# A change to a kernel

A Trainium2 kernel in Tile for eight cores. Each change is traced through the code before it is run; then its result is given, and at the end why.

## The inputs

From the reference program:

~~~python
D_MODEL = 1024
BATCH = 1
SEQ = 128
DEPTH = 2
DEC_BATCH = 1
DEC_SEQ = 1024
PAST_LEN = 256
GRID_W = 64
N_MIXERS = 2
N_GLA_LAYERS = (DEPTH + N_MIXERS - 1) // N_MIXERS
N_FNET_LAYERS = DEPTH // N_MIXERS
GLA_HEADS = 4
GLA_QK = D_MODEL // 2
GLA_V = D_MODEL
GLA_DK = GLA_QK // GLA_HEADS
GLA_DV = GLA_V // GLA_HEADS
GATE_RANK = 16
GATE_TAU = 16.0
CHUNK = 64
GLA_IN = 2 * GLA_QK + 2 * GLA_V + 2 * GATE_RANK
FNET_GROUPS = 4
FNET_GW = D_MODEL // FNET_GROUPS
FFN_DIM = 2816
CONV_W = 3
EPS = 1e-6
kernel_name = "hybrid_gla_fnet_diffusion_step"
_drawn_inputs = setup_float32
def setup_float32(seed: int = 0) -> dict:
    key = jax.random.key(0)
    ks = jax.random.split(key, 24)
    f32 = jnp.float32
    nrm = lambda k, shape, s: jax.random.normal(k, shape, f32) * s
    D = D_MODEL
    return {
        'x_prompt': nrm(ks[0], (BATCH, SEQ, D), 1.0),
        'x_sample': nrm(ks[1], (DEC_BATCH, DEC_SEQ, D), 1.0),
        'state_gla': nrm(ks[2], (DEC_BATCH, N_GLA_LAYERS, 2, GLA_HEADS, GLA_DK, GLA_DV), 0.5),
        'c': nrm(ks[3], (DEC_BATCH, D), 1.0),
        'c_ctx': nrm(ks[4], (D,), 1.0),
        'norm_mix_g': 1.0 + nrm(ks[5], (DEPTH, D), 0.02),
        'norm_ffn_g': 1.0 + nrm(ks[6], (DEPTH, D), 0.02),
        'w_mod': nrm(ks[7], (DEPTH, D, 6 * D), 0.5 * D ** -0.5),
        'b_mod': nrm(ks[8], (DEPTH, 6 * D), 0.02),
        'gla_w_in': nrm(ks[9], (N_GLA_LAYERS, D, GLA_IN), D ** -0.5),
        'gla_w_g2': nrm(ks[10], (N_GLA_LAYERS, 2, GATE_RANK, GLA_QK), GATE_RANK ** -0.5),
        'gla_b_g': nrm(ks[11], (N_GLA_LAYERS, 2, GLA_QK), 0.1),
        'gla_norm_g': 1.0 + nrm(ks[12], (N_GLA_LAYERS, GLA_DV), 0.02),
        'gla_w_o': nrm(ks[13], (N_GLA_LAYERS, GLA_V, D), GLA_V ** -0.5),
        'fnet_w_in': nrm(ks[14], (N_FNET_LAYERS, D, D), D ** -0.5),
        'fnet_w_o': nrm(ks[15], (N_FNET_LAYERS, D, D), D ** -0.5),
        'ffn_w_up': nrm(ks[16], (DEPTH, D, 2 * FFN_DIM), D ** -0.5),
        'ffn_conv_w': nrm(ks[17], (DEPTH, CONV_W, FFN_DIM), CONV_W ** -0.5),
        'ffn_conv_b': nrm(ks[18], (DEPTH, FFN_DIM), 0.02),
        'ffn_w_down': nrm(ks[19], (DEPTH, FFN_DIM, D), FFN_DIM ** -0.5),
        'final_norm_g': 1.0 + nrm(ks[20], (D,), 0.02),
    }
def setup_float32(seed=0):
    import zlib
    import numpy as np
    out = dict(_drawn_inputs(seed))
    spreads = {}
    factors = {'state_gla': 8.0,
     'norm_ffn_g': 7.225,
     'gla_norm_g': 8.0,
     'ffn_conv_b': 8.0,
     'final_norm_g': 2.946}
    for name, (base, spread) in spreads.items():
        noise = np.random.default_rng([zlib.crc32(name.encode()), seed]).standard_normal(out[name].shape)
        drawn = base * np.exp(spread * noise) if base else spread * noise
        out[name] = __import__('jax').numpy.asarray(drawn.astype(out[name].dtype))
    for name, factor in factors.items():
        out[name] = (out[name] * factor).astype(out[name].dtype)
    return out
def setup_inputs():
    return {k: jnp.asarray(v).astype(jnp.bfloat16) for k, v in setup_float32(0).items()}
~~~

## The kernel

This version passes the check below. Parts that the changes do not touch are left out, as marked.

~~~python
import numpy as np
import ml_dtypes
from concourse import bass, mybir
BF = mybir.dt.bfloat16
F32 = mybir.dt.float32
OP = mybir.AluOpType
AF = mybir.ActivationFunctionType
AX = mybir.AxisListType
ALL = [list(range(8))]
C8 = ("core_a", "core_b", "hbm")
T = 144
FB = [(0, 128), (128, 128), (256, 96)]
def input_shard_spec():
    return {
        "x_prompt": (None, C8, None),
        "x_sample": (None, C8, None),
        "state_gla": (None, None, None, ("core_a", "core_b"), None, "hbm"),
        "c": (None, C8),
        "c_ctx": (C8,),
        "w_mod": (None, C8, None),
        "ffn_conv_w": (None, None, C8),
        "ffn_conv_b": (None, C8),
        "ffn_w_down": (None, C8, None),
    }
def _tables():
    p = np.arange(128)
    ident = np.eye(128)
# ... lines 28 to 31 left out
    sb = ((p[:, None] >= np.arange(16)[None, :]) & (p[:, None] < 16)).astype(np.float64)
# ... lines 33 to 41 left out
    small = np.concatenate([ident, ones, mf, mb, sf, sb, ccp, scp, cx, sx], axis=1)
# ... lines 43 to 45 left out
    for par in range(2):
        a2 = 2 * np.pi * ((t[:, None] * (2 * m + par)[None, :]) % 1024) / 1024
        for cs, fn in enumerate((np.cos, np.sin)):
            big[:, :, par, cs, :] = (fn(a2) / 32).reshape(4, 128, 512).transpose(1, 0, 2)
    return small.astype(ml_dtypes.bfloat16), big.reshape(128, 8192).astype(ml_dtypes.bfloat16)
def kernel(tc, ins, outs):
    nc = tc.nc
    V, S, P, G = nc.vector, nc.scalar, nc.tensor, nc.gpsimd
# ... lines 54 to 59 left out
    with tc.sbuf_pool(name="sb", bufs=1) as sp, tc.psum_pool(name="ps", bufs=8) as pp, \
            tc.manual_schedule(engines={ET.PE, ET.Activation, ET.DVE, ET.SP}):
        def sb(shape, dt=BF, name=None, tag=None, bufs=1):
            return sp.tile(shape, dt, name=name, tag=tag or name, bufs=bufs)
        def ps(dt=F32):
            return pp.tile([128, 512 if dt == F32 else 1024], dt, name="ps", tag="ps")
        def ld(out, in_, eng=None, after=None):
            i = (eng or nc.sync).dma_start(out=out, in_=in_)
# ... lines 68 to 73 stand in the diff
                inc = cc.remote_dma_broadcast_einops(dst, src, remote_sem=recv, **{kind: pat})
                cc.wait_inc(recv, inc, acquire=[dst])
        def a2a(dst, src):
            coll(dst, src, "R p S f -> S p R f", "rearrange")
        def ag(dst, src):
            coll(dst, src, "R p f -> S p R f", "repeat")
        def TT(o, a, b, op):
            return V.tensor_tensor(o, a, b, op)
        NLE = "natural_log_exp_and_others"
# ... lines 83 to 93 stand in the diff
        wr = sb([128, 8, 1024], BF, "wr")
        wo = sb([128, 8, 1024], BF, "wo")
        w2 = sb([33, 1024], BF, "w2", tag="A")
        s0 = sb([128, 2, 128], BF, "s0")
# ... lines 98 to 105 stand in the diff
        ld(craw[:, 1:2], ins["c_ctx"][:].rearrange("(p a) -> p a", a=1), nc.scalar)
        ld(wm0[:, 0:2048], ins["w_mod"][0, :, 0:2048])
        ld(xl[:], ins["x_sample"][0])
        ld(cst[:, 0:544], small_d[:, 0:544])
        ld(xc[:], ins["x_prompt"][0], nc.scalar)
        S.preload_act_table_set(SIL)
        ld(vrows[0:96, :], ins["b_mod"][:, :].rearrange("l (b q) -> (l b) q", q=128), nc.scalar)
        ld(vrows[96:112, :], ins["norm_mix_g"][:, :].rearrange("l (b q) -> (l b) q", q=128))
        ld(vrows[112:128, :], ins["norm_ffn_g"][:, :].rearrange("l (b q) -> (l b) q", q=128))
        ld(w2[0:16, 0:512], ins["gla_w_g2"][0, 0])
        ld(w2[16:32, 512:1024], ins["gla_w_g2"][0, 1])
        ld(w2[32:33, :], ins["gla_b_g"][0:1].rearrange("a z k -> a (z k)"))
        ld(wqk[:, :, 1024:1056], wiv[:, :, 3072:3104])
        ident = cst[:, 0:128]
# ... lines 120 to 124 left out
        cxT = cst[:, 1568:1696]
        sxT = cst[:, 1696:1824]
        sc = sb([128, 2], BF, "sc")
        S.activation(sc[:], craw[:], AF.Silu)
        S.preload_act_table_set(NLE)
        MOD = sb([128, 96, 2], F32, "MOD")
# ... lines 131 to 137 stand in the diff
                P.matmul(p[:, (b - b0) * 2:(b - b0) * 2 + 2], w[:, (b % 48) * 128 - cs:(b % 48) * 128 + 128 - cs], sc[:], start=True, stop=True)
            return V.tensor_copy(mp[:, b0:b1, :].rearrange("p a b -> p (a b)"), p[:, 0:(b1 - b0) * 2])
        def mods_ag(b0, b1):
            n = (b1 - b0) * 2
            ag(mall[:, :, 0:n], mp[:, b0:b1, :].rearrange("p a b -> p (a b)"))
        def mods_sum(b0, b1):
            n = (b1 - b0) * 2
            mv = MOD[:, b0:b1, :].rearrange("p a b -> p (a b)")
            V.tensor_reduce(mv, mall[:, :, 0:n].rearrange("p r f -> p f r"), AX.X, OP.add)
# ... lines 147 to 176 stand in the diff
                P.matmul(p[:, 0:w], ones, sqv[:, k, :], start=(k == 0), stop=(k == 7))
            S.activation(out, p[:, 0:w], AF.Ln, bias=epst[:], scale=1.0 / n)
            S.activation(out, out, AF.Exp, scale=-0.5)
        def gain(l, j, goff):
            g = sb([128, 8, 2], F32, f"G{l}{j}")
            b0 = l * 48 + (j + 1) * 8
# ... lines 183 to 198 stand in the diff
                for i in range(group):
                    for k in range(8):
                        P.matmul(p[:, i * wd:(i + 1) * wd], w[:, k, c0 + (b + i) * 128:c0 + (b + i + 1) * 128], rhs(k), start=(k == 0), stop=(k == 7))
                evict(b, p)
# ... lines 203 to 209 stand in the diff
        gl_ = sb([128, 8 * T], F32, "gl_", tag="yrA")
        PP = sb([128, 2, 4 * T + 1], F32, "PP", tag="u")
        V.memset(PP[:, 0, 0:1], 0.0)
        V.memset(PP[:, 1, 0:1], 0.0)
        for z in range(2):
            for i0 in (0, 2):
                p = ps()
                for i in range(2):
                    s = z * 4 + i0 + i
                    P.matmul(p[:, i * T:(i + 1) * T], w2[:, s * 128:(s + 1) * 128], glr[:], start=True, stop=True)
                c0, c1 = (z * 4 + i0) * T, (z * 4 + i0 + 2) * T
                S.activation(gl_[:, c0:c1], p[:, 0:2 * T], AF.Abs)
                V.tensor_scalar(gm[:, c0:c1], p[:, 0:2 * T], 0.0, None, OP.min)
# ... lines 223 to 239 stand in the diff
        D1, D2, Dd, Dl = DD1[:, 0], DD1[:, 1], DD2[:, 0], DD2[:, 1]
        Dc1 = sb([128, 8, 16], F32, "Dc1")
        Dc2 = sb([128, 8, 16], F32, "Dc2")
        dec = sb([128, 8, 2], F32, "dec")
        EAB = sb([128, 4, 8, 128], BF, "EAB", tag="yrB")
        E1, E2, Ep, Em = EAB[:, 0], EAB[:, 1], EAB[:, 2], EAB[:, 3]
# ... lines 246 to 248 left out
        QS = sb([128, 8, 128], BF, "QS", tag="act", bufs=3)
# ... lines 250 to 253 left out
        r16 = 1.0 / 16
        PSz = [PP[:, z, 0:576].rearrange("p (s t) -> p s t", t=T) for z in range(2)]
        PIz = [PP[:, z, 1:577].rearrange("p (s t) -> p s t", t=T) for z in range(2)]
        bc = lambda ap, n: ap.to_broadcast([128, 4, n])
        zsl = [slice(0, 4), slice(4, 8)]
# ... lines 259 to 264 stand in the diff
            V.tensor_tensor_scan(PP[:, z, 1:577], gm[:, zc], gl_[:, zc], 0.0, OP.add, OP.subtract)
            if z == 0:
                TT(D2[:, zs, :], X[:, :, 0:128], bc(PI_[:, :, 127:128], 128), OP.subtract)
# ... lines 268 to 278 stand in the diff
        M_(KS[:, 0:4, :], kl, E2[:, 0:4, :])
        M_(KSC[:, 0:4, :], kc, Ec2[:, 0:4, :])
        M_(KS[:, 4:8, :], kl, E1[:, 4:8, :])
# ... lines 282 to 345 stand in the diff
        S.activation(El[:, :, 64:128], Dl[:, :, 64:128], AF.Exp, scale=r16)
        S.activation(E1[:, 0:4, :], D1[:, 0:4, :], AF.Exp, scale=r16)
# ... lines 348 to 357 stand in the diff
        M_(KD[:, z0, :], kl, Em[:, z0, :])
        M_(KD[:, z1, :], kl, Ep[:, z1, :])
        M_(XL[:, z0, 0:64], kl[:, :, 0:64], El[:, z0, 0:64])
        M_(XL[:, z0, 64:128], ql[:, :, 64:128], El[:, z0, 64:128])
        M_(XL[:, z1, 0:64], ql[:, :, 0:64], El[:, z1, 0:64])
# ... lines 363 to 372 left out
        for z in range(2):
            p = ps()
            p1 = ps()
            for h in range(4):
                s = 4 * z + h
                P.matmul(p[:, h * 128:(h + 1) * 128], KD[:, s, :], QD[:, s, :], start=True, stop=True)
            for h in range(4):
                s = 4 * z + h
                P.matmul(p1[:, h * 64:(h + 1) * 64], XL[:, s, :], XL[:, s, 64:128] if z == 0 else XL[:, s, 0:64], start=True, stop=True)
            TT(A[:, 4 * z:4 * z + 4, :], p[:].rearrange("p (h t) -> p h t", h=4), mask[z].unsqueeze(1).to_broadcast([128, 4, 128]), OP.mult)
            pv = p1[:, 0:256].rearrange("p (h t) -> p h t", h=4)
            if z == 0:
                S.copy(A[0:64, 0:4, 64:128], pv[0:64])
            else:
                S.copy(A[64:128, 4:8, 0:64], pv[64:128])
        p = ps()
        for s in range(8):
# ... lines 390 to 429 stand in the diff
        S.copy(SsC[:, :, 0:128], Sh[2][:, 0:8, :])
        S.copy(SsC[:, :, 128:256], Sh[3][:, 1:9, :])
# ... lines 432 to 441 stand in the diff
        xg2 = sb([128, 8, T], F32, "xg2", tag="xg")
        HALF = ((0, 64), (64, 80))
        def o_half(hf):
            c0, w = HALF[hf]
            banks = []
            for b0 in ((0,) if hf == 0 else (0, 4)):
                nb = 8 if hf == 0 else 4
                p = ps()
                for bi in range(nb):
# ... lines 451 to 453 left out
                    for z in range(2):
                        P.matmul(p[:, lo:lo + 64], vt[:, blk * 128:(blk + 1) * 128], A[:, 4 * z + h, c0:c0 + 64], start=(z == 0), stop=False)
                    for z in range(2):
                        P.matmul(p[:, lo:lo + 64], SaL[:, blk, z * 128:(z + 1) * 128], QS[:, 4 * z + h, c0:c0 + 64], start=False, stop=(z == 1))
                    if hf == 1:
                        for z in range(2):
                            P.matmul(p[:, lo + 64:lo + 80], vct[:, blk * 128:(blk + 1) * 128], Ac[:, 4 * z + h, :], start=(z == 0), stop=False)
                        for z in range(2):
                            P.matmul(p[:, lo + 64:lo + 80], SaC[:, blk, z * 128:(z + 1) * 128], QC[:, 4 * z + h, :], start=False, stop=(z == 1))
                pv = p[:, 0:nb * w].rearrange("p (b t) -> p b t", b=nb)
                S.activation(osq[:, b0:b0 + nb, c0:c0 + w], pv, AF.Square)
                banks.append((b0, nb, pv))
            p = ps()
            orstd = sb([128, 4, 80], F32, "orstd")
            for h in range(4):
                for a in range(2):
                    P.matmul(p[:, h * w:(h + 1) * w], ones, osq[:, 2 * h + a, c0:c0 + w], start=(a == 0), stop=(a == 1))
            rv = orstd[:, :, 0:w]
            S.activation(rv, p[:, 0:4 * w].rearrange("p (h t) -> p h t", h=4), AF.Ln, bias=epst[:], scale=1.0 / 256)
            S.activation(rv, rv, AF.Exp, scale=-0.5)
            ot = sb([128, 8, 80], F32, "ot", tag="tmp")
            for b0, nb, pv in banks:
                for a in range(2):
                    TT(ot[:, b0 + a:b0 + nb:2, 0:w], pv[:, a:nb:2, :], orstd[:, b0 // 2:(b0 + nb) // 2, 0:w], OP.mult)
            TT(og[:, :, c0:c0 + w], ot[:, :, 0:w], RS[:, :, c0:c0 + w], OP.mult)
        def gadd(hf, d0, nd, pv, l, j):
# ... lines 480 to 482 left out
            TT(tmp[:, 0:nd, 0:64], pv[:, :, 0:64], gt[:, :, 0:1].to_broadcast([128, nd, 64]), OP.mult)
            if hf == 1:
                TT(tmp[:, 0:nd, 64:80], pv[:, :, 64:80], gt[:, :, 1:2].to_broadcast([128, nd, 16]), OP.mult)
            xv = xT[:, d0:d0 + nd, c0:c0 + w]
            TT(xv, tmp[:, 0:nd, 0:w], xv, OP.add)
            S.activation(sq[:, d0:d0 + nd, c0:c0 + w], xv, AF.Square)
        def proj_half(hf, w_, src, evict):
            c0, w = HALF[hf]
            for d0 in ((0,) if hf == 0 else (0, 4)):
                nd = 8 if hf == 0 else 4
                p = ps()
                for i in range(nd):
                    for k in range(8):
                        P.matmul(p[:, i * w:(i + 1) * w], w_[:, k, (d0 + i) * 128:(d0 + i + 1) * 128], src[:, k, c0:c0 + w] if src.shape[2] == T else src[:, k, :], start=(k == 0), stop=(k == 7))
                evict(d0, nd, p[:, 0:nd * w].rearrange("p (d t) -> p d t", d=nd))
        def scaled(hf, out, g, op=OP.mult):
            pass
        def norm_half(hf, gb, dst):
            c0, w = HALF[hf]
            g, bb = gb
            xgv = xg2[:, :, c0:c0 + w]
            TT(xgv[:, :, 0:64], xT[:, :, c0:c0 + 64], g[:, :, 0:1].to_broadcast([128, 8, 64]), OP.mult)
            if hf == 1:
                TT(xgv[:, :, 64:80], xT[:, :, 128:144], g[:, :, 1:2].to_broadcast([128, 8, 16]), OP.mult)
            rs = sb([128, T], F32, "rstd", bufs=2)
            rstd_of(sq[:, :, c0:c0 + w], w, rs[:, 0:w])
            TT(xgv, xgv, rs[:, 0:w].unsqueeze(1).to_broadcast([128, 8, w]), OP.mult)
            TT(dst[:, :, 0:64], xgv[:, :, 0:64], bb[:, :, 0:1].to_broadcast([128, 8, 64]), OP.add)
            if hf == 1:
                TT(dst[:, :, 64:80], xgv[:, :, 64:80], bb[:, :, 1:2].to_broadcast([128, 8, 16]), OP.add)
        hbuf = {}
        def hhalf(hf):
            return sb([128, 8, HALF[hf][1]], BF, f"h{'AB'[hf]}", tag=("vct", "hB")[hf])
        def ffn_in(hf, l, gb):
# ... lines 517 to 520 left out
            ag(H[:], f2(hh[:]))
            return H[:].rearrange("p r (k t) -> p r k t", k=8)
        o_half(0)
        proj_half(0, wo, og, lambda d0, nd, pv: gadd(0, d0, nd, pv, 0, 2))
        o_half(1)
        gb = {}
        def load_up(l):
            wu = sb([128, 8, 2, 352], BF, f"wu{l}", tag="wu")
            src = ins["ffn_w_up"][l].rearrange("(k p) n -> p k n", p=128)
            ld(wu[:, :, 0, :], src[:, :, bass.ds(pid * 352, 352)])
            ld(wu[:, :, 1, :], src[:, :, bass.ds(pid * 352 + 2816, 352)])
            return wu
        def load_down(l):
            wd = sb([128, 3, 1024], BF, f"wd{l}", tag="wd")
# ... lines 535 to 545 stand in the diff
        HB0 = ffn_in(1, 0, gb0)
# ... lines 547 to 556 stand in the diff
                    for k in range(8):
                        lw = wu[:, k, w, o:o + n]
                        if hf == 0:
                            P.matmul(bk[0][0:n, :], lw, H[:, :, k, :], start=(k == 0), stop=(k == 7))
                        else:
# ... lines 562 to 567 stand in the diff
                for i, pa in enumerate(pr[0]):
                    nr = 8 if hf == 0 else 4
                    src = pa[0:n, 0:nr * wt].rearrange("p (r t) -> p r t", t=wt)[:, :, 0:64]
                    dst = act[0:n, i * 4:i * 4 + nr, :]
                    S.activation(dst, src, AF.Identity, bias=cbv, scale=cwv(1))
                    V.scalar_tensor_tensor(dst[:, :, 1:64], src[:, :, 0:63], cwv(0), dst[:, :, 1:64], OP.mult, OP.add)
                    V.scalar_tensor_tensor(dst[:, :, 0:63], src[:, :, 1:64], cwv(2), dst[:, :, 0:63], OP.mult, OP.add)
                if hf == 1:
                    cb = sb([128, 130], F32, "cb")
                    actc = sb([128, 128], F32, "actc", tag="Dc1")
                    V.memset(cb[:, 0:130:129], 0.0)
                    for i, pa in enumerate(pr[0]):
                        S.copy(cb[0:n, 1 + 64 * i:65 + 64 * i].rearrange("p (r t) -> p r t", t=16), pa[0:n, 0:320].rearrange("p (r t) -> p r t", t=80)[:, :, 64:80])
                    S.activation(actc[0:n], cb[0:n, 1:129], AF.Identity, bias=cbv, scale=cwv(1))
                    V.scalar_tensor_tensor(actc[0:n], cb[0:n, 0:128], cwv(0), actc[0:n], OP.mult, OP.add)
                    V.scalar_tensor_tensor(actc[0:n], cb[0:n, 2:130], cwv(2), actc[0:n], OP.mult, OP.add)
# ... lines 584 to 586 left out
                for i, pg in enumerate(pr[1]):
                    nr = 8 if hf == 0 else 4
                    TT(u[0:n, b, i * 4:i * 4 + nr, :], sa[0:n, i * 4:i * 4 + nr, 0:wt], pg[0:n, 0:nr * wt].rearrange("p (r t) -> p r t", t=wt), OP.mult)
        def down_d(hf, wd, u, d, ys, dd, ei):
            wt = HALF[hf][1]
            for i in ((0,) if hf == 0 else (0, 1)):
                nr = 8 if hf == 0 else 4
                p = ps()
                for b, (o, n) in enumerate(FB):
                    P.matmul(p[:, 0:nr * wt], wd[0:n, b, d * 128:(d + 1) * 128], u[0:n, b, 4 * i:4 * i + nr, :].rearrange("p r t -> p (r t)"), start=(b == 0), stop=(b == 2))
                e = (S.copy if (ei + i) % 2 else V.tensor_copy)
                e(ys[:, 4 * i:4 * i + nr, dd * wt:(dd + 1) * wt], p[:, 0:nr * wt].rearrange("p (r t) -> p r t", t=wt))
        def sum_piece(hf, yr, d0, l):
            wt = HALF[hf][1]
            p = ps()
            for r in range(8):
                P.matmul(p[:, 0:4 * wt], ident, yr[:, r, :], start=(r == 0), stop=(r == 7))
            gadd(hf, d0, 4, p[:, 0:4 * wt].rearrange("p (d t) -> p d t", d=4), l, 5)
        def ffn(l, wu, wd, HA, HB, mid_up, mid_down, next_half):
# ... lines 606 to 608 left out
            up_half(0, l, wu, HA, uA)
            mid_up()
            up_half(1, l, wu, HB, uB)
            mid_down()
            Y = []
            for hf in range(2):
# ... lines 615 to 618 left out
                Y.append((YS, YR))
            (YSA, YRA), (YSB, YRB) = Y
            for d in range(8):
                down_d(0, wd, uA, d, YSA[:, d // 4], d % 4, d)
                if d % 4 == 3:
                    a2a(YRA[:, d // 4], YSA[:, d // 4])
            S.preload_act_table_set(NLE)
            for d in range(8):
                down_d(1, wd, uB, d, YSB[:, d // 4], d % 4, d)
                if d % 4 == 3:
                    a2a(YRB[:, d // 4], YSB[:, d // 4])
# ... lines 630 to 635 left out
                sum_piece(1, YRB[:, i], 4 * i, l)
            next_half(1)
        fw = sb([128, 8, 1024], BF, "fw", tag="wqk")
        fo = sb([128, 8, 1024], BF, "fo", tag="wo")
        tab = sb([128, 4, 2, 2, 512], BF, "tab", tag="wv")
# ... lines 641 to 650 stand in the diff
            ag(fall[:], fin[:])
            for z in range(2):
                for h in range(4):
                    ld(outs[2][0, 0, z, h].rearrange("k (a d) -> k a d", a=2), fall[:, 2 * h:2 * h + 2, z * 128:(z + 1) * 128])
# ... lines 655 to 663 stand in the diff
        us = {}
        ur = sb([128, 8, T], BF, "ur", tag="og")
        def fnet_in(hf):
            hh = hhalf(hf)
            norm_half(hf, st["gb"], hh)
            c0, w = HALF[hf]
            u_ = sb([128, 8, w], BF, f"us{hf}", tag=("h", "orstd")[hf])
            proj_half(hf, fw, hh, lambda d0, nd, pv: S.copy(u_[:, d0:d0 + nd, :], pv))
            a2a(ur[:, :, c0:c0 + w], u_[:])
        ffn(0, wu0, wd0, HA0, HB0, mid_up0, mid_down0, fnet_in)
        wd1 = load_down(1)
        wu1 = st["wu"]
        uc = sb([128, 128], BF, "uc", tag="QC")
        V.tensor_copy(uc[:].rearrange("p (r t) -> p r t", t=16), ur[:, :, 128:144])
        pt = ps(BF)
        for r in range(8):
            P.transpose(pt[:, r * 128:(r + 1) * 128], ur[:, r, 0:128], ident)
        pt2 = ps(BF)
        P.transpose(pt2[:, 0:128], uc[:], ident)
# ... lines 683 to 685 left out
        S.copy(uhi[:], pt[:, 512:1024])
        TT(uab[:, 0, :], pt[:, 0:512], uhi[:], OP.add)
        TT(uab[:, 1, :], pt[:, 0:512], uhi[:], OP.subtract)
        S.copy(uct[:], pt2[:, 0:128])
        VS0 = sb([128, 8, 2, 64], BF, "VS0", tag="ysA")
        VS1 = sb([128, 8, 2, 80], BF, "VS1", tag="ysB")
        VR0 = sb([128, 8, 2, 64], BF, "VR0", tag="yrA")
        VR1 = sb([128, 8, 2, 80], BF, "VR1", tag="yrB")
        for cs_ in range(2):
            p = ps()
            P.matmul(p[:, 0:128], uct[:], (cxT, sxT)[cs_], start=True, stop=True)
            V.tensor_copy(VS1[:, :, cs_, 64:80], p[:, 0:128].rearrange("p (r t) -> p r t", t=16))
        f3 = lambda ap: ap.rearrange("p r a t -> p r (a t)")
        for par, VS, VR in ((0, VS0, VR0), (1, VS1, VR1)):
            for cs_ in range(2):
                p = ps()
                for t in range(4):
                    P.matmul(p[:], uab[:, par, t * 128:(t + 1) * 128], tab[:, t, par, cs_, :], start=(t == 0), stop=(t == 3))
                (V.tensor_copy if cs_ else S.copy)(VS[:, :, cs_, 0:64], p[:].rearrange("p (r t) -> p r t", t=64))
            a2a(f3(VR[:]), f3(VS[:]))
        fT = sb([128, 8, T], BF, "fT", tag="RS")
        for par, VR in ((0, VR0), (1, VR1)):
            w = 64 if par == 0 else 80
            for g0 in ((0,) if par == 0 else (0, 2)):
                ng = 4 if par == 0 else 2
                p = ps()
                for gi in range(ng):
                    for o in range(2):
                        n = 0
                        for tb, cs_ in ((ccT, 0), (scT, 1)):
                            for c in range(2):
                                P.matmul(p[:, (gi * 2 + o) * w:(gi * 2 + o + 1) * w], tb[:, c, o * 128:(o + 1) * 128], VR[:, 2 * (g0 + gi) + c, cs_, :], start=(n == 0), stop=(n == 3))
                                n += 1
                pv = p[:, 0:2 * ng * w].rearrange("p (b t) -> p b t", t=w)
                (S.copy if par == 0 or g0 else V.tensor_copy)(fT[:, 2 * g0:2 * g0 + 2 * ng, par:128:2], pv[:, :, 0:64])
                if par:
                    S.copy(fT[:, 2 * g0:2 * g0 + 2 * ng, 128:144], pv[:, :, 64:80])
# ... lines 723 to 727 left out
        def final(hf):
            c0, w = HALF[hf]
            yT = sb([128, 8, w], BF, f"yT{hf}", tag=("vct", "hB")[hf])
            xgv = xg2[:, :, c0:c0 + w]
            TT(xgv, xT[:, :, c0:c0 + w], BM2[:, 0:8].unsqueeze(2).to_broadcast([128, 8, w]), OP.mult)
            rs = sb([128, T], F32, "rstd", bufs=2)
            rstd_of(sq[:, :, c0:c0 + w], w, rs[:, 0:w])
            TT(yT[:], xgv, rs[:, 0:w].unsqueeze(1).to_broadcast([128, 8, w]), OP.mult)
            pt = ps(BF)
            for k in range(8):
                P.transpose(pt[0:w, k * 128:(k + 1) * 128], yT[:, k, :], ident)
            yl = sb([80, 1024], BF, f"yl{hf}", tag="og" if hf == 0 else "RS")
            S.copy(yl[0:w, 0:512], pt[0:w, 0:512])
            V.tensor_copy(yl[0:w, 512:1024], pt[0:w, 512:1024])
            ya = sb([w, 8, 1024], BF, f"ya{hf}", tag="wv" if hf == 0 else "wqk")
# ... lines 743 to 748 left out
~~~

## The check

Each version is built for the chip and then run in the instruction-level simulator with its race detector on. The run must end, and the outputs must be finite and agree with the reference within bounds. A version can fail by a data race, a semaphore race, a deadlock, NaN or inf, wrong values, a read of memory that it has not written, or a refusal by the build. The simulator fills memory that was never written with NaN and refuses most reads of bytes that still belong to an earlier tile. Tile gives a tile its slot at its first write; tiles of one tag take their slots in the order in which the code first writes them, while other ready work may be reordered; a deadlock over slots is found when the kernel is built.

## Change 1, to the kernel above

~~~diff
--- before.py
+++ after.py
@@ -68,6 +68,11 @@
             if after is not None:
                 tc.add_manual_dep(i.ins, after.ins.name, SYNC)
             return i
+        chain = []
+        def ldc(out, in_, n=3):
+            i = ld(out, in_, after=chain[-n] if len(chain) >= n else None)
+            chain.append(i)
+            return i
         def coll(dst, src, pat, kind):
             with tc.collective(replica_groups=ALL, shared_outs=[dst], sems=1) as cc:
                 (recv,) = cc.sems
@@ -83,11 +88,11 @@
         SIL = "silu_and_others"
         cst = sb([128, small_np.shape[1]], BF, "cst")
         xl = sb([128, 1024], BF, "xl", tag="act", bufs=3)
-        xc = sb([16, 1024], BF, "xc", tag="vct")
+        xc = sb([16, 1024], BF, "xc", tag="og")
         craw = sb([128, 2], BF, "craw")
         vrows = sb([128, 128], BF, "vrows")
-        vrows2 = sb([32, 128], BF, "vrows2")
-        cw_rows = sb([18, 128], BF, "cw_rows")
+        vrows2 = sb([10, 128], BF, "vrows2")
+        cwr = sb([8, 352], BF, "cwr")
         wm0 = sb([128, 6144], BF, "wm0")
         wqk = sb([128, 8, 1056], BF, "wqk")
         wv = sb([128, 8, 1024], BF, "wv")
@@ -98,8 +103,13 @@
         epst = sb([128, 1], F32, "epst")
         V.memset(epst[:], 1e-6)
         V.memset(w2[:], 0.0)
-        V.memset(vrows2[:], 0.0)
-        V.memset(cw_rows[:], 0.0)
+        G1 = sb([128, 5632], BF, "G1", tag="wu")
+        vct = sb([128, 1024], BF, "vct")
+        ksct = G1[:, 3200:4224].rearrange("p (a t) -> p a t", a=8)
+        G.memset(ksct, 0.0)
+        G.memset(vct[:], 0.0)
+        ssq = sb([128, 2], F32, "ssq")
+        V.memset(ssq[:], 1.0)
         wiv = ins["gla_w_in"][0].rearrange("(k p) n -> p k n", p=128)
         wov = ins["gla_w_o"][0].rearrange("(k p) n -> p k n", p=128)
         ld(craw[:, 0:1], ins["c"][0].rearrange("(p a) -> p a", a=1), nc.scalar)
@@ -131,7 +141,7 @@
         BM = sb([128, 128], F32, "BM")
         BM2 = sb([128, 64], F32, "BM2")
         mp = sb([128, 96, 2], F32, "mp")
-        mall = sb([128, 8, 96], F32, "mall")
+        mall = sb([128, 8, 112], F32, "mall")
         def mods_part(b0, b1, w, cs):
             p = ps()
             for b in range(b0, b1):
@@ -147,30 +157,47 @@
             TT(MOD[:, b0:b1, :], MOD[:, b0:b1, :], BM[:, b0:b1].unsqueeze(2).to_broadcast([128, b1 - b0, 2]), OP.add)
         ev = mods_part(0, 16, wm0, 0)
         mods_ag(0, 16)
-        for o in (512, 768):
-            ld(wqk[:, :, o:o + 256], wiv[:, :, o:o + 256], after=ev)
+        ld(wqk[:, :, 512:768], wiv[:, :, 512:768], after=ev)
+        ldc(wqk[:, :, 768:1024], wiv[:, :, 768:1024])
         for o in (0, 256, 512, 768):
-            ld(wv[:, :, o:o + 256], wiv[:, :, 1024 + o:1280 + o])
+            ldc(wv[:, :, o:o + 256], wiv[:, :, 1024 + o:1280 + o])
         for o in (0, 256):
-            ld(wqk[:, :, o:o + 256], wiv[:, :, o:o + 256])
-        for o in (0, 256):
-            ld(wr[:, :, o:o + 256], wiv[:, :, 2048 + o:2304 + o])
+            ldc(wqk[:, :, o:o + 256], wiv[:, :, o:o + 256])
+        ldc(s0[:], ins["state_gla"][0, 0, :, 0].rearrange("z k d -> k z d"))
+        for o in (0, 256, 512, 768):
+            ldc(wr[:, :, o:o + 256], wiv[:, :, 2048 + o:2304 + o])
+        ld(vrows2[0:8, :], ins["final_norm_g"][:].rearrange("(b q) -> b q", q=128))
+        ld(vrows2[8:10, :], ins["gla_norm_g"][0].rearrange("(b q) -> b q", q=128))
+        ld(cwr[0:6, :], ins["ffn_conv_w"][:, :, :].rearrange("l t n -> (l t) n"))
+        ld(cwr[6:8, :], ins["ffn_conv_b"][:, :])
+        ldc(wm0[:, 2048:5120], ins["w_mod"][0, :, 2048:5120])
+        for o in (0, 256, 512, 768):
+            ldc(wo[:, :, o:o + 256], wov[:, :, o:o + 256])
         xT = sb([128, 8, T], F32, "xT")
         sq = sb([128, 8, T], BF, "sq")
-        pt = ps(BF)
+        rs0 = sb([128, 2], F32, "rs0")
+        sqf = sq[:].rearrange("p k t -> p (k t)")
+        S.activation(sqf[:, 0:1024], xl[:], AF.Square, accum_out=ssq[:, 0:1])
+        S.activation(sqf[0:16, 0:1024], xc[:], AF.Square, accum_out=ssq[0:16, 1:2])
+        S.activation(rs0[:], ssq[:], AF.Ln, bias=epst[:], scale=1.0 / 1024)
+        S.activation(rs0[:], rs0[:], AF.Exp, scale=-0.5)
+        xnl = sb([128, 1024], BF, "xnl", tag="act", bufs=3)
+        xnc = sb([16, 1024], BF, "xnc", tag="RS")
+        V.tensor_scalar(xnl[:], xl[:], rs0[:, 0:1], None, OP.mult)
+        V.tensor_scalar(xnc[:], xc[:], rs0[0:16, 1:2], None, OP.mult)
+        pn0, pn1, pnc = ps(BF), ps(BF), ps(BF)
         for k in range(8):
-            P.transpose(pt[:, k * 128:(k + 1) * 128], xl[:, k * 128:(k + 1) * 128], ident)
-        pt2 = ps(BF)
+            P.transpose((pn0, pn1)[k // 4][:, (k % 4) * 128:(k % 4 + 1) * 128], xnl[:, k * 128:(k + 1) * 128], ident)
         for k in range(8):
-            P.transpose(pt2[:, k * 16:(k + 1) * 16], xc[:, k * 128:(k + 1) * 128], ident[0:16, 0:16])
-        ptv, pt2v = pt[:].rearrange("p (k t) -> p k t", k=8), pt2[:, 0:128].rearrange("p (k t) -> p k t", k=8)
-        S.activation(sq[:, :, 0:128], ptv, AF.Square)
-        S.activation(sq[:, :, 128:144], pt2v, AF.Square)
-        V.tensor_copy(xT[:, :, 0:128], ptv)
-        V.tensor_copy(xT[:, :, 128:144], pt2v)
+            P.transpose(pnc[:, k * 16:(k + 1) * 16], xnc[:, k * 128:(k + 1) * 128], ident[0:16, 0:16])
         pt = ps(BF)
         P.transpose(pt[:, 0:128], vrows[:], ident)
         V.tensor_copy(BM[:], pt[:, 0:128])
+        px, pxc = ps(BF), ps(BF)
+        for k in range(8):
+            P.transpose(px[:, k * 128:(k + 1) * 128], xl[:, k * 128:(k + 1) * 128], ident)
+        for k in range(8):
+            P.transpose(pxc[:, k * 16:(k + 1) * 16], xc[:, k * 128:(k + 1) * 128], ident[0:16, 0:16])
         def rstd_of(sqv, w, out, n=1024.0):
             p = ps()
             for k in range(8):
@@ -183,16 +210,15 @@
             V.scalar_tensor_tensor(g[:], MOD[:, b0:b0 + 8, :], 1.0, BM[:, goff:goff + 8].unsqueeze(2).to_broadcast([128, 8, 2]), OP.add, OP.mult)
             b1 = l * 48 + j * 8
             return g, MOD[:, b1:b1 + 8, :]
-        rstd = sb([128, T], F32, "rstd", bufs=2)
-        rstd_of(sq, T, rstd[:])
-        xg = sb([128, 8, T], F32, "xg")
-        TT(xg[:], xT[:], rstd[:].unsqueeze(1).to_broadcast([128, 8, T]), OP.mult)
         mods_sum(0, 16)
         g, bb = gain(0, 0, 96)
         hT = sb([128, 8, T], BF, "h")
-        for k in range(8):
-            V.tensor_scalar(hT[:, k, 0:128], xg[:, k, 0:128], g[:, k, 0:1], bb[:, k, 0:1], OP.mult, OP.add)
-            S.activation(hT[:, k, 128:144], xg[:, k, 128:144], AF.Identity, bias=bb[:, k, 1:2], scale=g[:, k, 1:2])
+        for k in range(4):
+            V.tensor_scalar(hT[:, k, 0:128], pn0[:, k * 128:(k + 1) * 128], g[:, k, 0:1], bb[:, k, 0:1], OP.mult, OP.add)
+            S.activation(hT[:, 4 + k, 0:128], pn1[:, k * 128:(k + 1) * 128], AF.Identity, bias=bb[:, 4 + k, 0:1], scale=g[:, 4 + k, 0:1])
+        hct = sb([128, 8, 16], F32, "hct", tag="Dc1")
+        TT(hct[:], pnc[:, 0:128].rearrange("p (k t) -> p k t", k=8), g[:, :, 1:2].to_broadcast([128, 8, 16]), OP.mult)
+        TT(hT[:, :, 128:144], hct[:], bb[:, :, 1:2].to_broadcast([128, 8, 16]), OP.add)
         def proj(w, c0, rhs, nb, evict, group=2, wd=T):
             for b in range(0, nb, group):
                 p = ps()
@@ -203,7 +229,7 @@
         p = ps()
         for k in range(8):
             P.matmul(p[0:32, 0:T], wqk[:, k, 1024:1056], hT[:, k, :], start=(k == 0), stop=(k == 7))
-        glr = sb([33, T], BF, "glr")
+        glr = sb([33, T], BF, "glr", tag="vrows")
         V.memset(glr[32:33, :], 1.0)
         V.tensor_copy(glr[0:32, :], p[0:32, 0:T])
         gm = sb([128, 8 * T], F32, "gm", tag="xg")
@@ -223,17 +249,16 @@
             zc = slice(z * 4 * T, (z + 1) * 4 * T)
             S.activation(gl_[:, zc], gl_[:, zc], AF.Exp, scale=-1.0)
             S.activation(gl_[:, zc], gl_[:, zc], AF.Ln, bias=1.0)
+        S.copy(xT[:, :, 0:128], px[:].rearrange("p (k t) -> p k t", k=8))
+        S.copy(xT[:, :, 128:144], pxc[:, 0:128].rearrange("p (k t) -> p k t", k=8))
         qk = sb([128, 8, T], BF, "qk", tag="act", bufs=3)
-        G1 = sb([128, 5632], BF, "G1", tag="wu")
         vT = G1[:, 0:1152].rearrange("p (a t) -> p a t", a=8)
         KS = G1[:, 1152:2176].rearrange("p (a t) -> p a t", a=8)
         kst = G1[:, 2176:3200].rearrange("p (a t) -> p a t", a=8)
-        ksct = G1[:, 3200:4224].rearrange("p (a t) -> p a t", a=8)
         El = G1[:, 4224:5248].rearrange("p (a t) -> p a t", a=8)
         KSC = G1[:, 5248:5376].rearrange("p (a t) -> p a t", a=8)
         hk = lambda k: hT[:, k, :]
         f2 = lambda ap: ap.rearrange("p a t -> p (a t)")
-        V.memset(ksct, 0.0)
         proj(wqk, 512, hk, 4, lambda b, p: S.copy(f2(qk[:, 4 + b:6 + b, :]), p[:, 0:2 * T]))
         DD1 = sb([128, 2, 8, 128], F32, "DD1", tag="HA")
         DD2 = sb([128, 2, 8, 128], F32, "DD2", tag="HB")
@@ -259,6 +284,18 @@
         ql, kl = qk[:, 0:4, 0:128], qk[:, 4:8, 0:128]
         qc, kc = qk[:, 0:4, 128:144], qk[:, 4:8, 128:144]
         M_ = lambda o, a, b: TT(o, a, b, OP.mult)
+        def GD(z):
+            zs, X, PS_, PI_ = zsl[z], (PIz if z == 0 else PSz)[z], PSz[z], PIz[z]
+            GT = lambda o, a, b: G.tensor_tensor(o, a, b, OP.subtract)
+            for i in range(2):
+                GT(Dd[:, zs, 64 * i:64 * i + 64], X[:, :, 64 * i:64 * i + 64], bc(PI_[:, :, 64 * i + 31:64 * i + 32], 64))
+            GT(Dl[:, zs, :], X[:, :, 0:128], bc(PI_[:, :, 63:64], 128))
+            if z == 1:
+                GT(D2[:, zs, :], X[:, :, 0:128], bc(PI_[:, :, 127:128], 128))
+                GT(Dc2[:, zs, :], X[:, :, 128:144], bc(PI_[:, :, 143:144], 16))
+            else:
+                GT(D1[:, zs, :], X[:, :, 0:128], bc(PS_[:, :, 0:1], 128))
+                GT(Dc1[:, zs, :], X[:, :, 128:144], bc(PS_[:, :, 128:129], 16))
         for z in range(2):
             zs, X, PS_, PI_ = zsl[z], (PIz if z == 0 else PSz)[z], PSz[z], PIz[z]
             zc = slice(z * 4 * T, (z + 1) * 4 * T)
@@ -268,11 +305,13 @@
                 TT(Dc2[:, zs, :], X[:, :, 128:144], bc(PI_[:, :, 143:144], 16), OP.subtract)
                 S.activation(E2[:, zs, :], D2[:, zs, :], AF.Exp, scale=-r16)
                 S.activation(Ec2[:, zs, :], Dc2[:, zs, :], AF.Exp, scale=-r16)
+                GD(0)
             else:
                 TT(D1[:, zs, :], X[:, :, 0:128], bc(PS_[:, :, 0:1], 128), OP.subtract)
                 TT(Dc1[:, zs, :], X[:, :, 128:144], bc(PS_[:, :, 128:129], 16), OP.subtract)
                 S.activation(E1[:, zs, :], D1[:, zs, :], AF.Exp, scale=r16)
                 S.activation(Ec1[:, zs, :], Dc1[:, zs, :], AF.Exp, scale=r16)
+                GD(1)
             TT(dec[:, zs, 0:1], PI_[:, :, 127:128], PS_[:, :, 0:1], OP.subtract)
             TT(dec[:, zs, 1:2], PI_[:, :, 143:144], PS_[:, :, 128:129], OP.subtract)
         S.activation(dec[:], dec[:], AF.Exp, scale=r16)
@@ -282,64 +321,51 @@
         M_(KSC[:, 4:8, :], kc, Ec1[:, 4:8, :])
         proj(wv, 0, hk, 8, lambda b, p: S.copy(f2(vT[:, b:2 + b, :]), p[:, 0:2 * T]))
         vt = sb([128, 1024], BF, "vt", tag="act", bufs=3)
-        vct = sb([128, 1024], BF, "vct")
-        V.memset(vct[:], 0.0)
         pk = ps(BF)
         for s in range(8):
             P.transpose(pk[:, s * 128:(s + 1) * 128], KS[:, s, :], ident)
         V.tensor_copy(f2(kst), pk[:])
-        pkc = ps(BF)
-        for s in range(8):
-            P.transpose(pkc[0:16, s * 128:(s + 1) * 128], KSC[:, s, :], ident)
-        V.tensor_copy(f2(ksct[0:16]), pkc[0:16, :])
         pv = ps(BF)
         for b in range(8):
             P.transpose(pv[:, b * 128:(b + 1) * 128], vT[:, b, 0:128], ident)
         V.tensor_copy(vt[:], pv[:])
+        pkc = ps(BF)
+        for s in range(8):
+            P.transpose(pkc[0:16, s * 128:(s + 1) * 128], KSC[:, s, :], ident)
+        S.copy(f2(ksct[0:16]), pkc[0:16, :])
         pvc = ps(BF)
         for b in range(8):
             P.transpose(pvc[0:16, b * 128:(b + 1) * 128], vT[:, b, 128:144], ident)
+        Us2 = sb([128, 2, 8, 130], F32, "Us2", tag="ysA")
+        Ur2 = sb([128, 2, 8, 130], F32, "Ur2", tag="ysB")
+        UsL32, UsC32, UrL32, UrC32 = Us2[:, 0], Us2[:, 1], Ur2[:, 0], Ur2[:, 1]
+        UsC, UrC, UsL, UrL = (t.bitcast(BF) for t in (UsC32, UrC32, UsL32, UrL32))
+        decv = dec[:].rearrange("p (z h) c -> p h z c", z=2)
+        for a in range(2):
+            V.tensor_copy(UsL32[:, a:8:2, 128:130], decv[:, :, :, 0])
+        for h in range(4):
+            p = ps()
+            for z in range(2):
+                P.matmul(p[:, z * 256:(z + 1) * 256], kst[:, 4 * z + h, :], vt[:, h * 256:(h + 1) * 256], start=True, stop=True)
+            o = UsL[:, 2 * h:2 * h + 2, 0:256].rearrange("p a (z d) -> p z a d", z=2)
+            i = p[:].rearrange("p (z a d) -> p z a d", z=2, a=2)
+            (S.copy if h % 2 == 0 else V.tensor_copy)(o, i)
+        a2a(UrL32, UsL32)
         S.copy(vct[0:16, :], pvc[0:16, :])
-        Us32 = sb([128, 8, 260], F32, "Us", tag="ysA")
-        Ur32 = sb([128, 8, 260], F32, "Ur", tag="ysB")
-        Us, Ur = Us32[:].bitcast(BF), Ur32[:].bitcast(BF)
+        for a in range(2):
+            V.tensor_copy(UsC32[:, a:8:2, 128:130], decv[:, :, :, 1])
         for h in range(4):
-            dv = Us32[:, 2 * h:2 * h + 2, 256:260]
-            for a in range(2):
-                V.tensor_copy(dv[:, a, :].rearrange("p (c z) -> p z c", c=2), dec[:].rearrange("p (z h) c -> p h z c", z=2)[:, h])
-        for h in range(4):
-            for ci, (kk, vv) in enumerate(((kst, vt), (ksct, vct))):
-                p = ps()
-                for z in range(2):
-                    P.matmul(p[:, z * 256:(z + 1) * 256], kk[:, 4 * z + h, :], vv[:, h * 256:(h + 1) * 256], start=True, stop=True)
-                o = Us[:, 2 * h:2 * h + 2, ci * 256:ci * 256 + 256].rearrange("p a (z d) -> p z a d", z=2)
-                i = p[:].rearrange("p (z a d) -> p z a d", z=2, a=2)
-                ev = (S.copy if ci == 0 else V.tensor_copy)(o, i)
-        a2a(Ur32[:], Us32[:])
-        for o in (512, 768):
-            ld(wr[:, :, o:o + 256], wiv[:, :, 2048 + o:2304 + o], after=ev)
-        ld(wm0[:, 2048:3072], ins["w_mod"][0, :, 2048:3072])
-        ld(s0[:], ins["state_gla"][0, 0, :, 0].rearrange("z k d -> k z d"))
-        ld(vrows2[0:8, :], ins["final_norm_g"][:].rearrange("(b q) -> b q", q=128))
-        ld(vrows2[8:10, :], ins["gla_norm_g"][0].rearrange("(b q) -> b q", q=128))
-        for l in range(2):
-            ld(vrows2[10 + l * 3:12 + l * 3, :], ins["ffn_conv_b"][l, 0:256].rearrange("(b q) -> b q", q=128))
-            ld(vrows2[12 + l * 3:13 + l * 3, 0:96], ins["ffn_conv_b"][l:l + 1, 256:352])
-            for b, (o, n) in enumerate(FB):
-                ld(cw_rows[l * 9 + b * 3:l * 9 + b * 3 + 3, 0:n], ins["ffn_conv_w"][l, :, o:o + n])
+            p = ps()
+            for z in range(2):
+                P.matmul(p[:, z * 256:(z + 1) * 256], ksct[:, 4 * z + h, :], vct[:, h * 256:(h + 1) * 256], start=True, stop=True)
+            o = UsC[:, 2 * h:2 * h + 2, 0:256].rearrange("p a (z d) -> p z a d", z=2)
+            i = p[:].rearrange("p (z a d) -> p z a d", z=2, a=2)
+            (S.copy if h % 2 == 0 else V.tensor_copy)(o, i)
+        a2a(UrC32, UsC32)
         proj(wqk, 0, hk, 4, lambda b, p: S.mul(f2(qk[:, b:2 + b, :]), p[:, 0:2 * T], 128.0 ** -0.5))
-        for z in range(2):
-            zs, X, PS_, PI_ = zsl[z], (PIz if z == 0 else PSz)[z], PSz[z], PIz[z]
-            for i in range(2):
-                TT(Dd[:, zs, 64 * i:64 * i + 64], X[:, :, 64 * i:64 * i + 64], bc(PI_[:, :, 64 * i + 31:64 * i + 32], 64), OP.subtract)
-            TT(Dl[:, zs, :], X[:, :, 0:128], bc(PI_[:, :, 63:64], 128), OP.subtract)
-            if z == 1:
-                TT(D2[:, zs, :], X[:, :, 0:128], bc(PI_[:, :, 127:128], 128), OP.subtract)
-                TT(Dc2[:, zs, :], X[:, :, 128:144], bc(PI_[:, :, 143:144], 16), OP.subtract)
-            else:
-                TT(D1[:, zs, :], X[:, :, 0:128], bc(PS_[:, :, 0:1], 128), OP.subtract)
-                TT(Dc1[:, zs, :], X[:, :, 128:144], bc(PS_[:, :, 128:129], 16), OP.subtract)
         V.tensor_scalar(Dd, Dd, 640.0, -640.0, OP.min, OP.max)
+        V.tensor_scalar(Dc1[:, 0:4, :], Dc1[:, 0:4, :], -1280.0, None, OP.max)
+        V.tensor_scalar(Dc2[:, 4:8, :], Dc2[:, 4:8, :], 1280.0, None, OP.min)
         S.activation(Ep, Dd, AF.Exp, scale=r16)
         S.activation(Em, Dd, AF.Exp, scale=-r16)
         S.activation(El[:, :, 0:64], Dl[:, :, 0:64], AF.Exp, scale=-r16)
@@ -348,10 +374,31 @@
         S.activation(E2[:, 4:8, :], D2[:, 4:8, :], AF.Exp, scale=-r16)
         S.activation(Ec1[:, 0:4, :], Dc1[:, 0:4, :], AF.Exp, scale=r16)
         S.activation(Ec2[:, 4:8, :], Dc2[:, 4:8, :], AF.Exp, scale=-r16)
-        V.tensor_scalar(Dc1[:, 0:4, :], Dc1[:, 0:4, :], -1280.0, None, OP.max)
-        V.tensor_scalar(Dc2[:, 4:8, :], Dc2[:, 4:8, :], 1280.0, None, OP.min)
         S.activation(Ecd[:, 0:4, :], Dc1[:, 0:4, :], AF.Exp, scale=-r16)
         S.activation(Ecd[:, 4:8, :], Dc2[:, 4:8, :], AF.Exp, scale=r16)
+        ShL = [sb([128, 9, 128], F32, f"ShL{i}", tag=("xg", "u")[i]) for i in range(2)]
+        ShC = sb([128, 2, 9, 128], F32, "ShC", tag="ysA")
+        Sh = [ShL[0], ShL[1], ShC[:, 0], ShC[:, 1]]
+        SsLC = sb([128, 2, 8, 256], BF, "SsLC", tag="HA")
+        SsL, SsC = SsLC[:, 0], SsLC[:, 1]
+        Sall = sb([128, 2, 8, 256], BF, "Sall", tag="yrA")
+        fin = sb([128, 256], BF, "fin")
+        dcv = (UrL32[:, :, 128:130], UrC32[:, :, 128:130])
+        V.tensor_copy(Sh[0][:, 0, :], s0[:, 0, :])
+        V.tensor_copy(Sh[1][:, 8, :], s0[:, 1, :])
+        V.memset(Sh[2][:, 0, :], 0.0)
+        V.memset(Sh[3][:, 8, :], 0.0)
+        S.copy(SsL[:, 0, 0:128], s0[:, 0, :])
+        S.copy(SsL[:, 7, 128:256], s0[:, 1, :])
+        def chain_step(ch, c):
+            src, dst, u = (c, c + 1, c) if ch % 2 == 0 else (8 - c, 7 - c, 7 - c)
+            V.scalar_tensor_tensor(Sh[ch][:, dst, :], Sh[ch][:, src, :], dcv[ch // 2][:, u, ch % 2:ch % 2 + 1], (UrL, UrC)[ch // 2][:, u, (ch % 2) * 128:(ch % 2) * 128 + 128], OP.mult, OP.add)
+        for c in range(7):
+            for ch in range(2):
+                chain_step(ch, c)
+            S.copy(SsL[:, c + 1, 0:128], Sh[0][:, c + 1, :])
+            ev = S.copy(SsL[:, 6 - c, 128:256], Sh[1][:, 7 - c, :])
+        a2a(Sall[:, 0], SsL)
         z0, z1 = zsl
         M_(QD[:, z0, :], ql, Ep[:, z0, :])
         M_(QD[:, z1, :], ql, Em[:, z1, :])
@@ -390,40 +437,18 @@
             P.matmul(p[0:16, s * 16:(s + 1) * 16], KDC[:, s, :], QC[:, s, :], start=True, stop=True)
         for z in range(2):
             TT(Ac[0:16, 4 * z:4 * z + 4, :], p[0:16, 64 * z:64 * z + 64].rearrange("p (h t) -> p h t", h=4), mask16[z][0:16].unsqueeze(1).to_broadcast([16, 4, 16]), OP.mult)
-        ShL = sb([128, 2, 9, 128], F32, "ShL", tag="HB")
-        ShC = sb([128, 2, 9, 128], F32, "ShC", tag="ysA")
-        Sh = [ShL[:, 0], ShL[:, 1], ShC[:, 0], ShC[:, 1]]
-        SsLC = sb([128, 2, 8, 256], BF, "SsLC", tag="HA")
-        SsL, SsC = SsLC[:, 0], SsLC[:, 1]
-        Sall = sb([128, 2, 8, 256], BF, "Sall", tag="yrA")
-        fin = sb([128, 256], BF, "fin")
-        dcv = Ur32[:, :, 256:260]
-        V.tensor_copy(Sh[0][:, 0, :], s0[:, 0, :])
-        V.tensor_copy(Sh[1][:, 8, :], s0[:, 1, :])
-        V.memset(Sh[2][:, 0, :], 0.0)
-        V.memset(Sh[3][:, 8, :], 0.0)
-        S.copy(SsL[:, 0, 0:128], s0[:, 0, :])
-        S.copy(SsL[:, 7, 128:256], s0[:, 1, :])
-        def chain_step(ch, c):
-            src, dst, u = (c, c + 1, c) if ch % 2 == 0 else (8 - c, 7 - c, 7 - c)
-            V.scalar_tensor_tensor(Sh[ch][:, dst, :], Sh[ch][:, src, :], dcv[:, u, ch:ch + 1], Ur[:, u, ch * 128:ch * 128 + 128], OP.mult, OP.add)
-        for c in range(7):
-            for ch in range(2):
-                chain_step(ch, c)
-            S.copy(SsL[:, c + 1, 0:128], Sh[0][:, c + 1, :])
-            ev = S.copy(SsL[:, 6 - c, 128:256], Sh[1][:, 7 - c, :])
-        a2a(Sall[:, 0], SsL)
         S.preload_act_table_set(SIL)
-        for o in (0, 256, 512, 768):
-            ld(wo[:, :, o:o + 256], wov[:, :, o:o + 256], after=ev)
-        evm = mods_part(16, 24, wm0, 0)
         RS = sb([128, 8, T], BF, "RS")
         proj(wr, 0, hk, 8, lambda b, p: S.activation(f2(RS[:, b:b + 2, :]), p[:, 0:2 * T], AF.Silu))
         S.preload_act_table_set(NLE)
         pt = ps(BF)
-        P.transpose(pt[:, 0:32], vrows2[:], ident[0:32, 0:32])
-        P.transpose(pt[:, 32:50], cw_rows[:], ident[0:18, 0:18])
-        V.tensor_copy(BM2[:, 0:50], pt[:, 0:50])
+        P.transpose(pt[:, 0:10], vrows2[:], ident[0:10, 0:10])
+        for b, (o, n) in enumerate(FB):
+            P.transpose(pt[0:n, 10 + 8 * b:18 + 8 * b], cwr[:, o:o + n], ident[0:8, 0:8])
+        V.tensor_copy(BM2[:, 0:26], pt[:, 0:26])
+        V.tensor_copy(BM2[0:96, 26:34], pt[0:96, 26:34])
+        mods_part(16, 40, wm0, 0)
+        mods_ag(16, 40)
         for c in range(8):
             for ch in range(2, 4):
                 chain_step(ch, c)
@@ -432,10 +457,9 @@
         a2a(Sall[:, 1], SsC)
         V.tensor_copy(fin[:, 0:128], Sh[2][:, 8, :])
         V.tensor_copy(fin[:, 128:256], Sh[3][:, 0, :])
-        mods_ag(16, 24)
-        for b in range(8):
-            V.tensor_scalar(RS[:, b, :], RS[:, b, :], BM2[:, 8 + b % 2:9 + b % 2], None, OP.mult)
-        mods_sum(16, 24)
+        for b in range(2):
+            V.tensor_scalar(RS[:, b:8:2, :], RS[:, b:8:2, :], BM2[:, 8 + b:9 + b], None, OP.mult)
+        mods_sum(16, 40)
         SaL, SaC = Sall[:, 0], Sall[:, 1]
         og = sb([128, 8, T], BF, "og")
         osq = W3[:, 0:1152].rearrange("p (a t) -> p a t", a=8)
@@ -535,11 +559,7 @@
             ld(wd[:, 0:2, :], ins["ffn_w_down"][l, 0:256].rearrange("(b p) n -> p b n", p=128))
             ld(wd[0:96, 2, :], ins["ffn_w_down"][l, 256:352, :])
             return wd
-        ld(wm0[:, 3072:5120], ins["w_mod"][0, :, 3072:5120])
         wu0 = load_up(0)
-        mods_part(24, 40, wm0, 0)
-        mods_ag(24, 40)
-        mods_sum(24, 40)
         gb0 = gain(0, 3, 112)
         HA0 = ffn_in(0, 0, gb0)
         proj_half(1, wo, og, lambda d0, nd, pv: gadd(1, d0, nd, pv, 0, 2))
@@ -547,10 +567,12 @@
         S.preload_act_table_set(SIL)
         ld(wm0[:, 5120:6144], ins["w_mod"][0, :, 5120:6144])
         wd0 = load_down(0)
+        gate = []
+        epst2 = ssq[:, 0:1]
         def up_half(hf, l, wu, H, u):
             for b, (o, n) in enumerate(FB):
-                cwv = lambda t: BM2[0:n, 32 + l * 9 + b * 3 + t:33 + l * 9 + b * 3 + t]
-                cbv = BM2[0:n, 10 + l * 3 + b:11 + l * 3 + b]
+                cwv = lambda t: BM2[0:n, 10 + b * 8 + l * 3 + t:11 + b * 8 + l * 3 + t]
+                cbv = BM2[0:n, 16 + b * 8 + l:17 + b * 8 + l]
                 pr = []
                 for w in range(2):
                     bk = [ps()] if hf == 0 else [ps(), ps()]
@@ -562,6 +584,8 @@
                             for i in range(2):
                                 P.matmul(bk[i][0:n, 0:320], lw, H[:, 4 * i:4 * i + 4, k, :], start=(k == 0), stop=(k == 7))
                     pr.append(bk)
+                if hf == 0 and b == 2:
+                    gate.append(S.copy(epst2, epst[:]))
                 act = sb([128, 8, 64], F32, "act", tag="act", bufs=3)
                 sa = sb([128, 8, 80], BF, "sa", bufs=2)
                 wt = HALF[hf][1]
@@ -641,10 +665,7 @@
         wm1 = sb([128, 6144], BF, "wm1", tag="wr")
         fall = sb([128, 8, 256], BF, "fall", tag="ysA")
         def mid_up0():
-            mods_part(40, 48, wm0, 0)
-            mods_ag(40, 48)
-            mods_sum(40, 48)
-            ld(wm1[:], ins["w_mod"][1])
+            ld(wm1[:], ins["w_mod"][1], after=gate[0])
             ld(fw[:], ins["fnet_w_in"][0].rearrange("(k p) n -> p k n", p=128))
             ld(tab[:].rearrange("p a b c d -> p (a b c d)"), big_d[:, :])
             ld(cst[:, 544:1824], small_d[:, 544:1824])
@@ -655,9 +676,10 @@
             ld(fo[:], ins["fnet_w_o"][0].rearrange("(k p) n -> p k n", p=128))
         st = {}
         def mid_down0():
+            mods_part(40, 48, wm0, 0)
             mods_part(48, 96, wm1, 0)
-            mods_ag(48, 96)
-            mods_sum(48, 96)
+            mods_ag(40, 96)
+            mods_sum(40, 96)
             st["gb"] = gain(1, 0, 104)
             st["gb2"] = gain(1, 3, 120)
             st["wu"] = load_up(1)
~~~

### Trace

1. Hunks in order.
   - `ldc`: chains SP loads, each behind the third previous one.
   - Tiles: `xc` moves to tag og; `vrows2` is [10,128]; `cwr` [8,352] replaces `cw_rows`.
   - `G1`/`vct` are created early; `ksct` (a slice of `G1`) and `vct` are cleared by `G.memset`; `ssq` is new; `mall` widens to 112.
   - Loads of `s0`, the second half of `wr`, `wm0[:, 2048:5120]`, `wo`, `vrows2` and `cwr` move early.
   - The first norm becomes `accum_out` sums, `xnl`/`xnc`, and banks `pn0`, `pn1`, `pnc`, `px`, `pxc`.
   - `hT` reads PSUM; `hct` takes tag Dc1; `glr` takes tag vrows; `xT` is copied late.
   - `GD` moves subtractions to GpSimd.
   - `Us2`/`Ur2` [2,8,130] split one exchange in two; `ShL` moves to tags xg and u; the chain moves earlier.
   - `BM2` has new columns; modulation is regrouped to 16..40 and 40..96; `gate` delays `wm1`.

2. Load chain: can it stall SP for ever? The first three `ldc` calls have `after=None`; the fourth waits for the first, and the last `wo` load for the one three back. Every target was issued earlier, and needs at most `ev`, the DVE copy of `mods_part(0, 16, ...)`. That copy needs `wm0[:, 0:2048]` and `sc`, both from earlier loads. `wm0[:, 2048:5120]` does not overlap the first part. No cycle.

3. Slots. Tag act with three slots: `xl`, `xnl`, `qk`, then `vt` needs one of them free. The last reads of `xl` are the `px` transposes, ahead on PE. `QS` is read only after `vt` exists; its first write is in left-out lines, but the slot of `xnl` frees too, last read by the `pn0`/`pn1` transposes. Tag og: `xc` (last read by `pxc`), then `og`. Tag RS: `xnc` (last read by `pnc`), then `RS`. Tag vrows: the `BM` transpose precedes `glr`. Tag Dc1: `hct` is consumed by the `hT[:, :, 128:144]` add before `Dc1` is written. All are releases by earlier instructions.

4. `ssq` column 1 has sums only on partitions 0..15; does Ln read garbage in the rest? `V.memset(ssq[:], 1.0)` fills them. Both accumulators are F32. The scratch `sqf[:, 0:1024]` fits the 1152 elements of `sq`, and `gadd` rewrites `sq` (0:64, then 64:144) before the later norms. `rs0` = exp(-0.5·ln(mean+1e-6)), a per-token scale applied while tokens sit on partitions. That is the same normalisation, with one more bf16 rounding.

5. PSUM banks. First writes: mods, `pn0`, `pn1`, `pnc`, `pt`, `px`, `pxc`, then the `glr` bank: eight. The four gate banks then need four free: `pt`, mods and `pn0`, `pn1`, `pnc` can serve. The three last are read by the `hT` work, ahead of `glr` since `glr` needs `hT`. `px`/`pxc` stay held until the `S.copy(xT...)` after the Ln calls; ACT reaches those copies without needing a later PE bank. Can DVE and ACT collide? DVE reads `pn0` and `pnc`, ACT reads `pn1`: different banks. k=0 gives `hT[:,0]` and `hT[:,4]`, k=3 gives `hT[:,3]` and `hT[:,7]`; complete.

6. `GD` on GpSimd: operands are `PP`, `DD1`, `DD2`, `Dc1`, `Dc2`, all F32 SBUF. The Trainium skill says GpSimd cannot touch PSUM; none is touched. GD(0) writes D1/Dc1 rows 0:4 and Dd/Dl rows 0:4; GD(1) writes D2/Dc2 rows 4:8 and the other Dd/Dl rows. DVE writes the complementary rows. GD(0) follows the z=0 scan, GD(1) the z=1 scan. Each pair of `GT` calls writes distinct bytes, and none reads another's output, so the Q7 cores' loose ordering has nothing to expose. `ShL1` on tag u replaces `PP` (4608 in 4616 bytes), so its first DVE copy waits for GpSimd's reads; `GD` depends on no such copy.

7. Clamps of Dc1/Dc2 now precede the `Ec1`/`Ec2` exponentials. With -1280/16 = -80 the factor is about 2e-35 instead of something smaller. Invisible.

8. Exchange layout. 130 words = 128 words (256 bf16) + 2 decays. `UsL32[:, a:8:2, 128:130]` is [128,4,2], matching `decv[:, :, :, 0]` (h, z). `dcv[ch//2][:, u, ch%2]` picks z, and the payload column `(ch % 2) * 128` agrees with `(z d)`. Ch 0 at c=0 uses u=0, at c=6 u=6; ch 1 uses u=7 and then u=1. The C half runs c=7, u=7 and u=0. The `bitcast(BF)` is now on a slice whose last dimension is contiguous; offset 1040 words becomes 2080 elements. Plausible.

9. `ShC` takes ysA from `Us2`: its `V.memset` now comes soon after the sends. It waits until both sends have read `Us2`; the producers of both (`UsC` copies, decays) are earlier on ACT and DVE. `SsLC` replaces `DD1` on HA: the `D1`/`D2` exponentials precede it on ACT. `Sall` replaces `gl_` in yrA after the scans. `ShL0` replaces `gm` likewise. No cycle appears.

10. Zero rows: `ksct` and `vct` rows 16..127 feed the C matmuls. `G.memset(ksct, 0.0)` and `G.memset(vct[:], 0.0)` wrote them; `S.copy` into `[0:16]` is ordered after by the tile overlap.

11. BM2: columns 0..7 final norm, 8..9 gla norm, 10+8b+(l·3+t) conv taps, 16+8b+l bias. `cwr` rows 0..5 are (l t), 6..7 bias. For b=2, l=1, t=2: column 31, inside 26:34. Partitions 96..127 there are never written, and the reads use `BM2[0:n]` with n=96. `vrows2` is filled in 0:8 and 8:10, so dropping its memset leaves no hole. Transposes start at even columns 10, 18, 26 with even counts, so the Trainium skill's paired-word rule for 2-byte transposes is met.

12. Modulation: 16..40 gives n=48, 40..96 gives n=112 = the new `mall` width. `gadd` with j=2 needs 16..24 and `gain(0,3)` 24..40, both after `mods_sum(16, 40)`. Is 40..48 still in time? `mid_down0` sums it before `sum_piece(..., 5)`. `wm0[:, 5120:6144]` is loaded before the ffn.

13. `gate[0]` is filled in `up_half(0, ...)` at b=2, and `mid_up()` runs next. The copy reads `epst` and writes `ssq`, dead by then; the `wm1` load waits on ACT work that needs no later SP load.

14. Space: `mall` +512 bytes, `cwr` +448, while `glr` loses its own slot. Growth is about 1 KiB; the total cannot be formed.

15. Forecast: no certain fault found. The riskiest new access is the early reuse of ysA by `ShC` and of u by `ShL1`; the tile release behind `a2a(UrC32, UsC32)` and behind `GD` closes them. The residual doubt is a builder refusal at the sliced `bitcast` or space. A pass is expected.

Verdict before the run: it passes the check (chance of passing: 77 in 100).

### Result

The version passed the check.

## Why change 1 passed

A near version deadlocked:

~~~text
concourse.bass_interp.DeadlockException: Deadlock detected!
Tile glr_277 (needed by I-278, InstMemset from kernel.py::233) is waiting for a slot of tag 'glr' (without tag= or offset=, a tile's tag is its name) of pool 'sb' (bufs=1); all of that tag's slots are held by vrows2_116.
Tile wu0_1041 (needed by I-1042, InstDMACopy from kernel.py::67) is waiting for a slot of tag 'wu' of pool 'sb' (bufs=1); all of that tag's slots are held by G1_128.
If the tiles on a line above must be live at the same time, raise bufs= for their tag or give some of them another tag.
[cut]
~~~

From that version to this one:

~~~diff
--- before.py
+++ after.py
@@ -92,5 +92,5 @@
         craw = sb([128, 2], BF, "craw")
         vrows = sb([128, 128], BF, "vrows")
-        vrows2 = sb([10, 128], BF, "vrows2", tag="glr")
+        vrows2 = sb([10, 128], BF, "vrows2")
         cwr = sb([8, 352], BF, "cwr")
         wm0 = sb([128, 6144], BF, "wm0")
@@ -230,5 +230,5 @@
         for k in range(8):
             P.matmul(p[0:32, 0:T], wqk[:, k, 1024:1056], hT[:, k, :], start=(k == 0), stop=(k == 7))
-        glr = sb([33, T], BF, "glr")
+        glr = sb([33, T], BF, "glr", tag="vrows")
         V.memset(glr[32:33, :], 1.0)
         V.tensor_copy(glr[0:32, :], p[0:32, 0:T])
~~~

The near version broke at a one-slot tag shared by two tiles. Here `glr` takes the slot of `vrows`. The only reader of `vrows` is `P.transpose(pt[:, 0:128], vrows[:], ident)`, which stands on PE before the matmul that fills the bank copied into `glr`. Nothing later reads `vrows`, so `V.memset(glr[32:33, :], 1.0)` can get the slot.

The near version gave `vrows2` `tag="glr"` instead. The reader of `vrows2` is `P.transpose(pt[:, 0:10], vrows2[:], ident[0:10, 0:10])`, far down the code after `proj(wr, 0, hk, 8, ...)`. The gate matmuls that read `glr[:]` come before it on PE, whose order `tc.manual_schedule` fixes. So `glr` waited for `vrows2`, and its release waited behind work that needs `glr`. The message names this pair: `glr_277`, needed by I-278, held up by `vrows2_116`. Its second line, `wu0_1041` waiting for `G1_128`, is likely a consequence: the last reads of `G1` lie behind the same stall.

The deciding rule comes from the code and the message: with bufs=1, and on an engine whose order `tc.manual_schedule` fixes, the earlier tile's last reader must not stand behind a user of the later tile. The two tag edits, `vrows2` with its own tag and `glr` on `vrows`, each end the sharing that the message's first line reports.

On a chip. No chip run of this version is shown, and a pass in the simulator leaves that open.

The trace in hindsight. The step that decided it is 3, whose clause "the `BM` transpose precedes `glr`" states for `vrows` the condition that the near version broke for `vrows2`. The recount agrees: eight banks up to `glr`, 4608 against 4616 bytes for `ShL` and `PP`, 1152 elements in `sq`, offset 1040 words, column 31, 48 and 112 columns in `mall`, +512 and +448 bytes.

Step 3 says openly that the first write of `QS` is in left-out lines, and step 14 that the space total cannot be formed. The pass settles both, and step 15's doubts over the sliced `bitcast` and space, for the build. Step 15 called the reuse by `ShC` and `ShL1` riskiest and did not name the `glr` slot, which is where the near version failed.

To carry over. When a tile is moved onto another tile's one-slot tag under a manual schedule, find the earlier tile's last reader and check that it does not stand, on its engine, behind an instruction that needs the later tile.
